# A change to a kernel

A Trainium2 kernel in raw Bass. Each change is traced through the code before it is run; then its result is given, and at the end why.

## The inputs

From the reference program:

~~~python
D_MODEL = 1024
BATCH = 1
SEQ = 1024
DEPTH = 2
GRID_W = 64
CTX_LEN = 256
N_MIXERS = 2
MIXER_MLA = 0
MIXER_CONV = 1
N_HEADS = 8
QK_NOPE = 128
QK_ROPE = 64
V_HEAD = 128
Q_LORA = 256
KV_LORA = 128
CONV_W = 3
D_FF = ((8 * D_MODEL + 3 * 256 - 1) // (3 * 256)) * 256
ROPE_THETA = 10000.0
NORM_EPS = 1e-6
Q_BLOCK = 128
ATTN_SCALE = 1.0 / math.sqrt(QK_NOPE + QK_ROPE)
N_MLA_LAYERS = (DEPTH + N_MIXERS - 1) // N_MIXERS
N_CONV_LAYERS = DEPTH // N_MIXERS
kernel_name = "hybrid_mla_shortconv_dit_block"
_drawn_inputs = setup_inputs
def setup_inputs(seed: int = 0) -> dict:
    key = jax.random.key(seed)
    ks = jax.random.split(key, 24)
    f32 = jnp.float32
    def nrm(k, shape, scale):
        return jax.random.normal(k, shape, f32) * scale
    def gain(k, shape):
        return 1.0 + 0.02 * jax.random.normal(k, shape, f32)
    d = D_MODEL
    return {
        "x": nrm(ks[0], (BATCH, SEQ, d), 1.0),
        "c": nrm(ks[1], (BATCH, d), 1.0),
        "ctx": nrm(ks[2], (BATCH, CTX_LEN, d), 1.0),
        "c_ctx": nrm(ks[3], (d,), 1.0),
        "ada_w": nrm(ks[4], (DEPTH, d, 6 * d), 0.5 * d ** -0.5),
        "ada_b": nrm(ks[5], (DEPTH, 6 * d), 0.02),
        "norm_mix": gain(ks[6], (DEPTH, d)),
        "norm_ffn": gain(ks[7], (DEPTH, d)),
        "mla_w_dq": nrm(ks[8], (N_MLA_LAYERS, d, Q_LORA), d ** -0.5),
        "mla_q_norm": gain(ks[9], (N_MLA_LAYERS, Q_LORA)),
        "mla_w_uq": nrm(ks[10], (N_MLA_LAYERS, Q_LORA, N_HEADS * (QK_NOPE + QK_ROPE)), Q_LORA ** -0.5),
        "mla_w_dkv": nrm(ks[11], (N_MLA_LAYERS, d, KV_LORA + QK_ROPE), d ** -0.5),
        "mla_kv_norm": gain(ks[12], (N_MLA_LAYERS, KV_LORA)),
        "mla_w_ukv": nrm(ks[13], (N_MLA_LAYERS, KV_LORA, N_HEADS * (QK_NOPE + V_HEAD)), KV_LORA ** -0.5),
        "mla_w_o": nrm(ks[14], (N_MLA_LAYERS, N_HEADS * V_HEAD, d), (N_HEADS * V_HEAD) ** -0.5),
        "conv_w_in": nrm(ks[15], (N_CONV_LAYERS, d, 3 * d), d ** -0.5),
        "conv_w": nrm(ks[16], (N_CONV_LAYERS, CONV_W, d), CONV_W ** -0.5),
        "conv_w_out": nrm(ks[17], (N_CONV_LAYERS, d, d), d ** -0.5),
        "ffn_w_gate": nrm(ks[18], (DEPTH, d, D_FF), d ** -0.5),
        "ffn_w_up": nrm(ks[19], (DEPTH, d, D_FF), d ** -0.5),
        "ffn_w_down": nrm(ks[20], (DEPTH, D_FF, d), D_FF ** -0.5),
        "final_norm": gain(ks[21], (d,)),
    }
def setup_inputs(seed=0):
    import zlib
    import numpy as np
    out = dict(_drawn_inputs(seed))
    spreads = {}
    factors = {'ctx': 6.91,
     'norm_mix': 4.946,
     'norm_ffn': 6.331,
     'mla_q_norm': 8.0,
     'mla_kv_norm': 8.0,
     'final_norm': 2.752}
    for name, (base, spread) in spreads.items():
        noise = np.random.default_rng([zlib.crc32(name.encode()), seed]).standard_normal(out[name].shape)
        drawn = base * np.exp(spread * noise) if base else spread * noise
        out[name] = __import__('jax').numpy.asarray(drawn.astype(out[name].dtype))
    for name, factor in factors.items():
        out[name] = (out[name] * factor).astype(out[name].dtype)
    return out
~~~

## The kernel

This version passes the check below. Parts that the changes do not touch are left out, as marked.

~~~python
from collections import defaultdict
from contextlib import ExitStack
import numpy as np
import concourse.bass as bass
from concourse import mybir
F32 = mybir.dt.float32
F32R = mybir.dt.float32r
ALU = mybir.AluOpType
ACT = mybir.ActivationFunctionType
AX_X = mybir.AxisListType.X
P = 128
D = 1024
# ... lines 13 to 15 left out
KD = D // P
# ... lines 17 to 23 left out
CONV_BLOCKS = D // (2 * P)
# ... lines 25 to 29 left out
N_PE_MOD = 2 * KD
N_ATT_MOD = 4 * KD
PRO_TILES = 4
W_KV, W_KR, W_Q0, W_Q1 = range(PRO_TILES)
MASK16 = [(p + 16) % 32 for p in range(32)]
COND = 32
SEL_BANK = (4, 5)
# ... lines 37 to 41 left out
    def add(self, name, k=1):
        self.n[name] += k
    def at(self, name, back=0):
# ... lines 45 to 66 left out
        group = gb + 2 if k >= 6 else gb + 1
# ... lines 68 to 76 left out
        group, at = (gb, k + 2) if k + 2 < KT else (gb + 1, k + 2 - KT)
# ... lines 78 to 135 left out
AFTER = [(mod_col(0, SHIFT2), 2), (mod_col(1, SHIFT1), 3), (mod_col(1, SHIFT2), 4)]
GATES = [mod_col(0, GATE1), mod_col(0, GATE2), mod_col(1, GATE1), mod_col(1, GATE2)]
A, B = 0, 1
def wo_at(n):
    return PRO_TILES + (0, 1, 2, 3, 4, 5, 8, 9)[n]
def f0_at(n):
    return PRO_TILES + (n + 6 if n < 2 else n + 8)
CONV_AT = PRO_TILES + 8 + 6 * FFN_BLOCKS
# ... lines 144 to 156 left out
        out.extend(((phase, blk, name, f), at, slot) for name, f, at, slot in tiles)
# ... lines 158 to 241 left out
def build(nc, x_t, ctx_t, cc, c_row, ada_pe, ada_rows, vec, consts, rope, head_w, stream, out_t):
    ctx = ExitStack()
# ... lines 244 to 249 left out
    ident = sb("ident", [P], F32, 0)
    ones = sb("ones", [P], F32, 512)
    mods = sb("mods", [96], F32, 1024)
    vecs = sb("vecs", [163], F32, 1408)
    ctx_mod = sb("ctx_mod", [16], F32, 2080)
    svec = sb("svec", [5, KD], F32, 2144)
    sel = sb("sel", [2], F32, 2336)
# ... lines 257 to 266 left out
    bias_sb = sb("bias_sb", [PRO_TILES, 2], F32, 2720)
# ... lines 268 to 285 left out
    ada_ring = sb("ada_ring", [8, D], F32, K0)
    rx = [sb("rxa", [HT], F32, K0 + 34816), sb("rxc", [TC], F32, K0 + 32768), sb("rxb", [HT], F32, H0 + 32768)]
    A0 = K0 + 45056
    pw = sb("pw", [PRO_TILES, D], F32, A0)
    sw_hi = sb("sw_hi", [PRO_TILES, D], F32R, A0 + 16384)
    sw_lo = sb("sw_lo", [PRO_TILES, D], F32R, A0 + 32768)
    cw_hi, cw_lo = sb("cw_hi", [2, D], F32R, A0 + 49152), sb("cw_lo", [2, D], F32R, A0 + 57344)
# ... lines 293 to 295 left out
    ada_row = sb("ada_row", [D], F32, R0 + 4096)
# ... lines 297 to 309 left out
    cond = sb("cond", [KD, COND], F32, X0 + 11264)
    one_col = sb("one_col", [COND], F32, X0 + 12288)
# ... lines 312 to 367 left out
        tile, part = {"A11": (0, 0), "S3": (0, 0), "A12": (0, 1), "S4": (0, 1), "A21": (1, 0), "S1": (1, 0),
                      "A22": (1, 1)}[name]
        return rq[:, 2 * mat + tile, part * HT:(part + 1) * HT]
    ps = ctx.enter_context(nc.psum_tensor("ps", [P, 8, 512], F32))
    flat = ps[:].rearrange("p b n -> p (b n)")
    def sem(name):
        return ctx.enter_context(nc.semaphore("s_" + name))
    in_small, in_ctx, in_tab, in_row = (sem(n) for n in ("in_small", "in_ctx", "in_tab", "in_row"))
    in_x = [sem(f"in_x{k}") for k in range(KD)]
    in_xh = [[sem(f"in_x{half}{n}") for n in range(2)] for half in "ab"]
    in_ada = [sem(f"in_ada{k}") for k in range(8)]
    in_raw = [sem("in_raw0"), sem("in_raw1")]
    in_pw = [sem(f"in_pw{n}") for n in range(PRO_TILES)]
    x_top, sw_top, sw_low, shift_set, bias_mm, kv_t, q_t, q_first = (
        sem(n) for n in "x_top sw_top sw_low shift_set bias_mm kv_t q_t q_first".split())
    ada_row_a, ada_row_v, ada_sel, bias_row_set, bias_sel, bias_set, x_sq, sq_mm, sq_row = (
        sem(n) for n in "ada_row_a ada_row_v ada_sel bias_row_set bias_sel bias_set x_sq sq_mm sq_row".split())
    in_mod = [sem("in_mod0"), sem("in_mod1")]
    in_head, out_done = sem("in_head"), sem("out_done")
    in_modf = sem("in_modf")
    const_set, silu_done, ada_mm, mod_set, mod_p, mod_c, mod_out, mod_used, sv_set = (
        sem(n) for n in "const_set silu_done ada_mm mod_set mod_p mod_c mod_out mod_used sv_set".split())
    sqd, sqa, st_sum, st_sd, st_dg, st_bc, st_rs, n_lo = (
        sem(n) for n in "sqd sqa st_sum st_sd st_dg st_bc st_rs n_lo".split())
    t_hi, t_lo, pj, dn, xe = (sem(n) for n in ("t_hi", "t_lo", "pj", "dn", "xe"))
    kv_sq, q_sq, kr_t, kr_sh, kr_rot, kv_done, kr_done, q_done, tok_t, tok_h, tok_done = (
        sem(n) for n in "kv_sq q_sq kr_t kr_sh kr_rot kv_done kr_done q_done tok_t tok_h tok_done".split())
    hw_h, hw_l, uv_h, uv_l, rg, ra, rd, s_mm, mx, ex, ri, pv, ol_r, ol_l, q_sh, q_rot, q_ready = (
        sem(n) for n in "hw_h hw_l uv_h uv_l rg ra rd s_mm mx ex ri pv ol_r ol_l q_sh q_rot q_ready".split())
    o_h, sil, gm, cs, zm, gl, fin = (sem(n) for n in ("o_h", "sil", "gm", "cs", "zm", "gl", "fin"))
    v = sem("v")
    wait_end = sem("wait_end")
    in_q = [sem(f"in_q{n}") for n in range(4)]
    in_dn = [sem("in_dn0"), sem("in_dn1")]
    op_h, op_l, op_sum, prod = sem("op_h"), sem("op_l"), sem("op_sum"), sem("prod")
    b_sum, b_h, b_l, b_set = sem("b_sum"), sem("b_h"), sem("b_l"), sem("b_set")
# ... lines 404 to 410 stand in the diff
    sq_end, fin_a, fin_p = sem("sq_end"), sem("fin_a"), sem("fin_p")
    sq_last = [tmp[0], tmp[1], ab[0], ab[1]]
    HALF = (slice(0, HT), slice(HT, T))
    ALL = slice(None)
    def acc_of(j):
        if j == J_XB:
            return rstd[0]
        if j in (J_MIX + 2, J_MIX + 6):
            return acc_a
        return acc[1 if j in (J_CTX, J_KVC, J_KVB, J_QB) else 0] if j < J_MIX else acc[j % 2]
    def sq_of(j, n):
        return (sq_a if j in (J_MIX + 2, J_MIX + 6) else sq)[n % 2]
    def rstd_of(j):
        if j <= J_XB:
            return rx[j]
        return rstd[1 if j in (J_KVC, J_KVB, J_QB) else 0] if j < J_MIX else rstd[j % 2]
    def squares_home(j, k):
        if j == J_CTX:
            return sq4[k % 4][:, TC * (k // 4):TC * (k // 4 + 1)]
        return sq4[k % 4][:]
    SOURCES = {"a": (x0[0], x0_hi[0], x0_lo[0], HT, 0), "ctx": (ctx_sb, ctx_hi, ctx_lo, TC, KD),
               "b": (x0[1], x0_hi[1], x0_lo[1], HT, 2 * KD)}
    def k_cols(t, first, end, k):
        return t[:, first:end, k * P:(k + 1) * P]
    def scaled(n, of):
        return (sw_hi[:, n, :], sw_lo[:, n, :]) if of == "lat" else (cw_hi[:, n, :], cw_lo[:, n, :])
    def bias_of(tile, of):
        return bias_sb[:, tile, of:of + 1]
# ... lines 439 to 461 left out
        return 3 * KD + 2 * KD * turn + KD * half + k + 1
    def cols_of(t, n, width):
        return t[:, n:n + width] if isinstance(n, int) else t[:, bass.ds(n, width)]
    block = ctx.enter_context(nc.Block())
    @block.sync
    def _(sp):
        C = Counts()
        def tile_in(n, k):
            if C.n["t_lo"] >= 2:
                sp.wait_ge(t_lo, C.at("t_lo", 1))
            sp.dma_start(raw[k][:], tile_of(stream, n)).then_inc(in_raw[k], 16)
            C.add("t_lo")
        def ada_in(group, n):
            if group:
                sp.wait_ge(ada_mm, n // 4 + 1)
            sp.dma_start(ada_ring[:, n, :], ada_pe[KD * (1 - group) + n]).then_inc(in_ada[n], 16)
        def x_half_in(half):
            for n in range(2):
                ks = slice(4 * n, 4 * n + 4)
                sp.dma_start(x0[half][:, ks, :], x_view[:, ks, HALF[half]]).then_inc(in_xh[half][n], 16)
        sp.dma_start(ident[:], consts[:, 0:P]).then_inc(in_small, 16)
        sp.dma_start(cc_sb[:].rearrange("p k j -> p (k j)"), cc).then_inc(in_small, 16)
        sp.dma_start(ones[:], consts[:, P:2 * P]).then_inc(in_small, 16)
        sp.dma_start(vecs[:], vec).then_inc(in_small, 16)
        x_view = x_t.rearrange("(k p) t -> p k t", p=P)
# ... lines 487 to 493 stand in the diff
            ada_in(1, n)
        x_half_in(1)
        sp.dma_start(tab[:].rearrange("p a t -> p (a t)"), rope).then_inc(in_tab, 16)
        def head_in(n):
            sp.wait_ge(uv_l, C.at("uv_l"))
            sp.dma_start(hraw[:], tile_of(head_w, n)).then_inc(in_head, 16)
            C.add("uv_l")
        def mod_in(n, k):
            sp.wait_ge(mod_p, C.at("mod_p", 1))
            sp.dma_start(mod_raw[:, k, :], tile_of(ada_rows, n)).then_inc(in_mod[k], 16)
            C.add("mod_p")
        sp.wait_ge(pj, 4)
        sp.dma_start(hraw[:], head_w[0]).then_inc(in_head, 16)
        C.add("uv_l")
        sp.wait_ge(pj, 6)
        sp.dma_start(row_a[:], c_row.partition_broadcast(P)).then_inc(in_row, 16)
        for k in range(2):
            sp.dma_start(mod_raw[:, k, :], ada_rows[k]).then_inc(in_mod[k], 16)
        C.add("mod_p", 2)
        head_in(1)
        with sp.Fori(0, PASSES) as i:
            C.enter(i, {"uv_l": 2, "mod_p": 8})
            for j in range(2):
                head_in(i * 2 + (2 + j))
                for k in range(4):
# ... lines 519 to 522 left out
        def stream_in(first, end):
            for n in range(first, end):
# ... lines 525 to 610 left out
    def _(pe):
# ... lines 612 to 632 left out
                    last = nc.tensor.matmul(ps[:, bank, t:t + 1], part[:, t * P:(t + 1) * P], ones[:, 0:1],
                                            start=n == 0, stop=n == len(parts) - 1)
            last.then_inc(st_sum, 1)
        def square_rounds(j, bank, first, end):
            for k in range(first, end):
                pe.wait_ge(x_sq, KD * j + k + 1)
                at = COND * (k % 4)
                nc.tensor.matmul(ps[at:at + COND, bank, 0:job_cols(j)], one_col[:], squares_home(j, k),
                                 start=k < 4, stop=k >= 4).then_inc(sq_mm, 1)
        def job_bcast(j):
            pe.wait_ge(st_dg, j + 1)
            if j >= 1:
                pe.wait_ge(st_rs, j)
            for t in range(job_cols(j) // P):
                last = nc.tensor.matmul(ps[:, job_banks(j)[1], t * P:(t + 1) * P], ones[:], diag[:, t, :],
                                        start=True, stop=True)
            last.then_inc(st_bc, 1)
        def ada_rounds(group, bank):
            for part in range(2):
                ada_round(group, part, bank)
        def ada_round(group, part, bank):
            for n in range(4 * part, 4 * part + 4):
                pe.wait_ge(in_ada[n], 16 * (group + 1))
            for k in range(KD):
                j = k % 4
# ... lines 658 to 663 stand in the diff
            for m in range(KD):
                last = nc.tensor.matmul(ps[:, SEL_BANK[group], 2 * m:2 * m + 2], ada_row[:, m * P:(m + 1) * P], sel[:],
                                        start=True, stop=True)
            last.then_inc(ada_sel, 1)
        def bias_rounds(bank):
            pe.wait_ge(shift_set, 1)
            for k in range(KD):
                j = k % 4
                last = nc.tensor.matmul(ps[COND * j:COND * (j + 1), bank, :], cond[:, k, :],
                                        k_cols(pw, 0, PRO_TILES, k), start=k < 4, stop=k >= 4)
            last.then_inc(bias_mm, 1)
        def bias_select():
            pe.wait_ge(bias_row_set, 1)
            for n in range(PRO_TILES):
                last = nc.tensor.matmul(ps[:, SEL_BANK[1], 2 * n:2 * n + 2],
                                        bias_row[:, n * P:(n + 1) * P], sel[:], start=True, stop=True)
            last.then_inc(bias_sel, 1)
        def project(tile, bank, of, hooks=()):
            _, hi, lo, cols, first = SOURCES[of]
# ... lines 683 to 689 stand in the diff
                for at, what, *args in hooks:
                    if at == k and k < KD - 1:
                        what(*args)
            last.then_inc(pj, 1)
            for at, what, *args in hooks:
                if at == KD - 1:
                    what(*args)
# ... lines 697 to 707 stand in the diff
        job_sum(J_CTX)
        project(W_KV, 2, "ctx")
        pe.wait_ge(q_t, 2)
        project(W_KR, 3, "ctx", ((0, ada_select, 1), (1, square_rounds, J_XB, 1, 0, 4), (5, job_bcast, J_CTX)))
        project(W_KV, 0, "a", ((0, bias_rounds, 4), (4, square_rounds, J_XB, 1, 4, KD), (KD - 1, bias_select)))
        pe.wait_ge(sq_row, J_XB + 1)
        project(W_KR, 1, "a", ((0, job_sum, J_XB), (3, job_bcast, J_XB), (5, job_sum, J_QA)))
        def tiles_ready(phase, blk, name, f):
            if phase == "conv" and blk == 0 and name != "out":
                pe.wait_ge(cv_l, CONV_FIRST.index((name, f)) + 1)
                return
            pe.wait_ge(t_lo, TILE_N[phase, blk, name, f] + 1)
        kinds = []
        def ring(kind):
            if len(kinds) >= 2:
                if kinds[-2] in SPLIT_KINDS:
                    pe.wait_ge(rd, C.at("rd", int(kinds[-1] in SPLIT_KINDS)))
                else:
                    pe.wait_ge(ra, C.at("ra", 1))
            kinds.append(kind)
            C.add("ra")
            if kind in SPLIT_KINDS:
                C.add("rd")
            return 5 + (len(kinds) - 1) % 2
        def scores_part(group, n):
# ... lines 733 to 776 left out
        def out_part(d, m):
# ... lines 778 to 785 left out
            low = wo_lo if pair_n == 0 else w_lo
            for f in range(4):
# ... lines 788 to 792 left out
                last = nc.tensor.matmul(out, low[w], hi, start=False, stop=f == 3)
# ... lines 794 to 799 left out
        def item(kind, gb, k, last_pass=False):
            if kind == "S":
                return scores_part(gb, k)
            if kind == "T":
# ... lines 804 to 806 left out
                for j in range(4):
                    last = nc.tensor.transpose(ps[:, bank, j * P:(j + 1) * P],
                                               pbuf[:, 4 * (gb % 2) + j, k * P:(k + 1) * P], ident[:])
# ... lines 810 to 846 left out
        project(W_KV, 2, "b", ((1, job_bcast, J_QA), (2, job_sum, J_KVC), (5, job_bcast, J_KVC)))
        pe.wait_ge(kr_t, 1)
        project(W_KR, 3, "b", ((0, job_sum, J_KVA), (3, job_bcast, J_KVA)))
# ... lines 850 to 854 left out
        project(W_Q0, 3, "b", ((4, job_bcast, J_KVB),))
        project(W_Q1, 4, "b")
# ... lines 857 to 860 left out
        for b in TOK_ORDER:
            for t in range(min(4, KT - 4 * b)):
                last = nc.tensor.transpose(ps[:, 5 + b, t * P:(t + 1) * P],
                                           kvf[:, (4 * b + t) * P:(4 * b + t + 1) * P], ident[:])
# ... lines 865 to 1030 left out
        def conv(turn, job_b, job_a):
            for blk in range(CONV_BLOCKS):
                first, end = blk == 0, blk == CONV_BLOCKS - 1
                for e, (name, half, f) in enumerate(CONV_E):
                    tiles_ready("conv", blk, name, f)
                    if e >= 4 or not first:
# ... lines 1037 to 1044 left out
                    for k in range(KD):
# ... lines 1046 to 1048 left out
                        if first and e == 3 and k == 1:
                            job_sum(job_b)
                        if first and e == 4 and k == 1:
# ... lines 1052 to 1057 left out
                down_late(D_CONV + 2 * blk + 1, GL_CONV + 4 * blk + 3, job_a if end else None,
                          job_a if end else None)
# ... lines 1060 to 1088 left out
        for bank in (4, 5):
# ... lines 1090 to 1093 left out
    def _(act):
# ... lines 1095 to 1105 left out
            nc.scalar.activation(dst, src, ACT.Square).then_inc(sqd, 1)
        def job_sqrt(j):
            n = job_cols(j) // P
            act.wait_ge(st_sum, j + 1)
            if j >= 1:
                act.wait_ge(st_dg, j)
            nc.scalar.activation(sd[:, 0:n], ps[:, job_banks(j)[0], 0:n], ACT.Sqrt, bias=eps_c[:, 0:1],
                                 scale=1.0 / job_n(j)).then_inc(st_sd, 1)
        def job_out(j):
            act.wait_ge(st_bc, j + 1)
            copy(rstd_of(j)[:, 0:job_cols(j)], ps[:, job_banks(j)[1], 0:job_cols(j)]).then_inc(st_rs, 1)
        def tile_hi(dst, k, *free):
            C.add(f"in_raw{k}", 16)
            act.wait_ge(in_raw[k], C.at(f"in_raw{k}"))
            for sem_value in free:
                act.wait_ge(*sem_value)
            copy(dst, raw[k][:]).then_inc(t_hi, 1)
        def squares_tops(j, of, first=0, end=KD):
            full, hi, _, cols, _ = SOURCES[of]
            for k in range(first, end):
                n = KD * j + k
                act.wait_ge(in_ctx if of == "ctx" else in_xh["ab".index(of)][k // 4], 16)
                if k >= 4 and j != J_CTX:
                    act.wait_ge(sq_mm, n - 3)
                nc.scalar.activation(squares_home(j, k), full[:, k, :], ACT.Square).then_inc(x_sq, 1)
                copy(hi[:, k, :], full[:, k, :]).then_inc(x_top, 1)
# ... lines 1132 to 1146 stand in the diff
            act.wait_ge(st_sum, {J_KVC: J_CTX, J_KVA: J_QA, J_KVB: J_KVC}[j] + 1)
            nc.scalar.activation(acc_of(j)[:, 0:job_cols(j)], kvf[:, at:at + job_cols(j)], ACT.Square,
                                 bias=bias_of(W_KV, of), scale=1.0).then_inc(kv_sq, 1)
        def q_squares(j):
            act.wait_ge(q_t, 2 if j == J_QA else 4)
            act.wait_ge(st_sum, (J_XA if j == J_QA else J_KVB) + 1)
            nc.scalar.activation(acc_of(j)[:], tmp[0][:], ACT.Square, bias=bias_of(W_Q0, 0), scale=1.0)\
                .then_inc(q_sq, 1)
            nc.scalar.activation(sq[0][:], tmp[1][:], ACT.Square, bias=bias_of(W_Q1, 0), scale=1.0).then_inc(q_sq, 1)
        entries = [0]
        def ring_out(kind, k, gb, par, group_n):
            bank = 5 + entries[0] % 2
            entries[0] += 1
            C.add("rg")
            act.wait_ge(rg, C.at("rg"))
            if kind == "W":
                copy(wa_hi[:].rearrange("p k n -> p (k n)"), ps[:, bank, 0:QK * P]).then_inc(ra, 1)
            elif kind == "Q":
                copy(qa[par][0][:, HALF[k]], ps[:, bank, :]).then_inc(ra, 1)
            elif kind == "R":
                if k == 0 and (C.i is not None or C.n["q_ready"]):
                    act.wait_ge(q_ready, C.at("q_ready"))
                if k == 0:
                    C.add("q_ready")
                copy(qsb[k][:], ps[:, bank, :]).then_inc(ra, 1)
# ... lines 1172 to 1180 left out
        def top(phase, blk, name, f, *free):
# ... lines 1182 to 1185 left out
        def prepare(what, n, half=None):
            if what == "wo":
                top("out", 0, "wo", n, (q_ready, HEADS))
# ... lines 1189 to 1200 left out
            nc.scalar.activation(pbuf[:, buf, :], flat[:, TK * (j % 2):TK * (j % 2 + 1)], ACT.Exp,
                                 bias=nmax[:, j % 2:j % 2 + 1], scale=SCALE, accum_out=rsum[:, buf:buf + 1])\
                .then_inc(ex, 1)
        def item(kind, gb, k, group_n=0):
            if kind == "X":
                exp_tile(gb, k)
            elif kind in RING_KINDS:
                ring_out(kind, k, gb, head_parity(gb), group_n)
            elif kind == "HW":
                head_hi()
            elif kind == "UV":
                value_hi(head_parity(gb))
        def group(gb, last_pass, group_n):
            for kind, turn, k in group_script(gb, last_pass):
                item(kind, turn, k, group_n)
                if kind == "PV":
                    if last_pass and (gb, k) in PREP:
                        prepare(*PREP[gb, k])
        def mods_to_place(i):
            C.add("mod_p", 8)
            act.wait_ge(mod_p, C.at("mod_p"))
            copy(cols_of(mods, i * 8 + N_PE_MOD, 8), mod_new[:]).then_inc(mod_out, 1)
            C.add("mod_out")
        act.wait_ge(in_small, 64)
        act.wait_ge(const_set, 1)
# ... lines 1226 to 1237 stand in the diff
        job_sqrt(J_CTX)
        squares_tops(J_XB, "b", 4, KD)
        job_out(J_CTX)
        act.wait_ge(bias_mm, 1)
        copy(bias_row[:], ps[:, 4, :]).then_inc(bias_row_set, 1)
        square_row(J_XB, 1)
        item("HW", -3, 0)
        item("UV", -3, 0)
        act.wait_ge(bias_set, 1)
        job_sqrt(J_XB)
        q_squares(J_QA)
        kv_squares(J_KVC, T, 1, 1)
        job_out(J_XB)
        job_sqrt(J_QA)
        kv_squares(J_KVA, 0, 2, 0)
        item("W", -3, 0)
        job_out(J_QA)
        job_sqrt(J_KVC)
        job_out(J_KVC)
        job_sqrt(J_KVA)
        kv_squares(J_KVB, HT, 3, 0)
        act.wait_ge(q_done, 2)
        job_out(J_KVA)
        item("R", -3, 0)
        job_sqrt(J_KVB)
# ... lines 1263 to 1267 left out
        nc.scalar.activation(warm, eps_c[:, 0:1], ACT.Sqrt).then_inc(warmed, 1)
        for at, b in enumerate(TOK_ORDER):
# ... lines 1270 to 1274 left out
        for entry in FIRST_ITEMS:
            item(*entry)
            if entry == QUERY_B_SUM:
                job_sqrt(J_QB)
                act.wait_ge(warmed, 1)
                nc.scalar.activation(warm, eps_c[:, 0:1], ACT.Exp).then_inc(warmed, 1)
# ... lines 1281 to 1297 left out
        def h_top_of(turn, half, k):
            shift, _ = AFTER[turn]
            act.wait_ge(h_mul, KD * (2 * turn + half) + k + 1)
            nc.scalar.activation(h[0][:, k, HALF[half]], tmp[k % 2][:], ACT.Identity,
                                 bias=mods[:, shift + k:shift + k + 1], scale=1.0).then_inc(h_top, 1)
# ... lines 1303 to 1307 left out
        def h_full_of(turn, k):
            shift, _ = AFTER[turn]
            act.wait_ge(h_mul, KD * (2 * turn + B) + k + 1)
            nc.scalar.activation(b_full[k // KH][:, k % KH, :], tmp[k % 2][:], ACT.Identity,
                                 bias=mods[:, shift + k:shift + k + 1], scale=1.0).then_inc(b_set, 1)
# ... lines 1313 to 1402 left out
        def ffn_wino(phase, turn, d_before, jobs_b, jobs_a):
            s0 = 0 if phase == "f0" else WINO
            for f in range(2):
                top(phase, 0, "down", f, (dn, 8 * d_before + 8))
# ... lines 1407 to 1437 left out
        def final(jobs_b):
# ... lines 1439 to 1447 left out
            for m in range(KD - 2, KD):
                nc.scalar.mul(x[:, m, HALF[B]], x[:, m, HALF[B]],
# ... lines 1450 to 1469 left out
        def conv(turn, jobs_b, jobs_a):
            for blk in range(CONV_BLOCKS):
                first, end = blk == 0, blk == CONV_BLOCKS - 1
                d = D_CONV + 2 * blk
                for f in range(2):
                    top("conv", blk, "out", f, (dn, 8 * d))
                gate_out(blk, "c", A, 0)
                gate_out(blk, "b", A, 0)
                if first:
                    job_sqrt(jobs_b)
                gate_out(blk, "c", A, 1)
                if first:
# ... lines 1482 to 1487 left out
                if not end:
                    top("conv", blk + 1, "c", 0, free)
                    top("conv", blk + 1, "x", 0, free)
                else:
                    top("f1", 0, "gate", 0, free)
                    top("f1", 0, "up", 0, free)
                gate_out(blk, "c", B, 1)
                free = (pj, conv_pj(blk, "x", B, 1))
                if not end:
                    top("conv", blk + 1, "c", 1, free)
                    gate_out(blk, "b", B, 0)
                    top("conv", blk + 1, "x", 1, free)
                    top("conv", blk + 1, "b", 0, (pj, conv_pj(blk, "b", B, 0)))
                    gate_out(blk, "b", B, 1)
                    top("conv", blk + 1, "b", 1, (pj, conv_pj(blk, "b", B, 1)))
                    continue
                top("f1", 0, "gate", 1, free)
                gate_out(blk, "b", B, 0)
                top("f1", 0, "up", 1, free)
# ... lines 1507 to 1517 left out
        for n in range(4, 6):
            top("out", 0, "wo", n)
# ... lines 1520 to 1524 left out
        for n in range(6, 8):
            top("out", 0, "wo", n)
# ... lines 1527 to 1529 left out
        for f in range(2):
            top("f0", 0, "gate", f)
            top("f0", 0, "up", f)
# ... lines 1533 to 1538 left out
        act.wait_ge(sv_set, 1)
# ... lines 1540 to 1551 left out
    def _(dve):
        C = Counts()
        def own(ins):
            ins.then_inc(v, 1)
            C.add("v")
            dve.wait_ge(v, C.at("v"))
        def lo_part(dst, full, hi):
            return nc.vector.tensor_tensor(dst, full, hi.bitcast(F32), ALU.subtract)
        def job_diag(j):
            n = job_cols(j) // P
            dve.wait_ge(st_sd, j + 1)
            own(nc.vector.reciprocal(rr[:, 0:n], sd[:, 0:n]))
            if j >= 1:
                dve.wait_ge(st_bc, j)
            nc.vector.tensor_tensor(diag[:, 0:n, :], ident[:].unsqueeze(1).broadcast_to([P, n, P]),
                                    rr[:, 0:n].unsqueeze(2).broadcast_to([P, n, P]), ALU.mult).then_inc(st_dg, 1)
        def tile_lo(dst, hi, k):
            C.add("t_hi")
            dve.wait_ge(t_hi, C.at("t_hi"))
            lo_part(dst, raw[k][:], hi).then_inc(t_lo, 1)
        own(nc.vector.memset(eps_c[:], EPS))
        own(nc.vector.memset(one_col[:], 0.0))
        own(nc.vector.memset(one_col[:, 0:1], 1.0))
        nc.vector.memset(cond[:], 0.0).then_inc(const_set, 1)
        def scale_vec(row, mod_scale, w):
            return nc.vector.scalar_tensor_tensor(out=svec[:, row, :], in0=mod_scale, scalar=1.0,
                                                  in1=norm_w[:, w * KD:(w + 1) * KD], op0=ALU.add, op1=ALU.mult)
        def lows(of, first, end):
            full, hi, lo, _, at = SOURCES[of]
            for k in range(first, end):
# ... lines 1582 to 1592 stand in the diff
            nc.vector.tensor_copy(ada_row[:, HT:D], ps[:, bank, :]).then_inc(ada_row_v, 1)
        def ada_picked(group):
# ... lines 1595 to 1601 stand in the diff
            dve.wait_ge(st_rs, x_job + 1)
            return nc.vector.tensor_tensor(dst, ps[:, bank, 0:n], rx[x_job][:, 0:n], ALU.mult)
        def latents(j, at, of):
            part = kvf[:, at:at + job_cols(j)]
            dve.wait_ge(st_rs, j + 1)
            own(nc.vector.tensor_scalar(part, part, bias_of(W_KV, of), kvn_w, ALU.add, ALU.mult))
            own(nc.vector.tensor_tensor(part, part, rstd_of(j)[:, 0:job_cols(j)], ALU.mult))
            own(nc.vector.tensor_copy(ckv_hi[:, at:at + job_cols(j)], part))
            own(lo_part(ckv_lo[:, at:at + job_cols(j)], part, ckv_hi[:, at:at + job_cols(j)]))
            nc.vector.memset(mx_raw[:], 0.0).then_inc(kv_done, 1)
        def keys_in(n, bank, x_job, n_pj, of):
            cols = job_cols(x_job)
            part = rsb[n % 2][:, 0:cols]
            if n:
                by_rstd(part, bank, x_job, n_pj).then_inc(kr_t, 1)
            dve.wait_ge(kr_t, n + 1)
            own(nc.vector.tensor_scalar(part, part, bias_of(W_KR, of), None, ALU.add))
            if n:
                nc.vector.stream_shuffle(rsh[n % 2][:], rsb[n % 2][:], MASK16).then_inc(kr_sh, 1)
                if n == 2:
                    dve.wait_ge(kr_sh, 2)
        def keys_out(n, at, cols):
            if n == 1:
                dve.wait_ge(kr_rot, 1)
            own(nc.vector.tensor_copy(kr_hi[:, at:at + cols], rsb[n % 2][:, 0:cols]))
            lo_part(kr_lo[:, at:at + cols], rsb[n % 2][:, 0:cols], kr_hi[:, at:at + cols]).then_inc(kr_done, 1)
        def queries(j, half, parts=range(QK)):
            dve.wait_ge(st_rs, j + 1)
            for k in parts:
                own(nc.vector.tensor_scalar(tmp[k][:], tmp[k][:], bias_of(W_Q0 + k, 0), qn_w[:, k:k + 1], ALU.add,
# ... lines 1632 to 1655 left out
        def rope_done(k, par, first):
# ... lines 1657 to 1660 left out
            low = q[64:128, HALF[k]]
            last = lo_part(low, qsb[k][64:128, :], low)
            if k == 0 and first:
# ... lines 1664 to 1668 left out
        def to_x(d, m, gate):
# ... lines 1670 to 1673 left out
            nc.vector.scalar_tensor_tensor(out=x[:, m, HALF[half]], in0=ps[:, out_bank(d, m), :],
                                           scalar=mods[:, gate + m:gate + m + 1], in1=x[:, m, HALF[half]],
                                           op0=ALU.mult, op1=ALU.add).then_inc(xe, 1)
        def low(phase, blk, name, f):
# ... lines 1678 to 1685 left out
        def prepare(what, n, half=None):
            if what == "wo":
                low("out", 0, "wo", n)
            else:
                split_head(n, half)
        def mods_ready():
            first = slice(N_PE_MOD, N_PE_MOD + N_ATT_MOD - 8)
            dve.wait_ge(mod_out, HEADS // 2 - 1)
            own(nc.vector.tensor_tensor(mods[:, first], mods[:, first], adab[:, first], ALU.add))
            scale_vec(2, mods[:, mod_col(0, SCALE2):mod_col(0, SCALE2) + KD], 1).then_inc(sv_set, 1)
# ... lines 1696 to 1703 left out
        def row_max(j):
            C.add("s_mm")
            dve.wait_ge(s_mm, C.at("s_mm"))
            own(nc.vector.tensor_reduce(mx_raw[:, j % 2:j % 2 + 1], flat[:, TK * (j % 2):TK * (j % 2 + 1)], AX_X,
# ... lines 1708 to 1710 left out
        def row_inverse(gb):
            C.add("ex", 4)
            dve.wait_ge(ex, C.at("ex"))
            first = 4 * (gb % 2)
            own(nc.vector.reciprocal(rinv[:, first:first + 4], rsum[:, first:first + 4]))
            nc.vector.tensor_tensor(inv_diag[:], ident[:].unsqueeze(1).broadcast_to([P, 4, P]),
                                    rinv[:, first:first + 4].unsqueeze(2).broadcast_to([P, 4, P]), ALU.mult)\
# ... lines 1718 to 1745 left out
        def mod_row(gb, k):
            n = 2 * gb + k
            C.add(f"in_mod{k}", 16)
            dve.wait_ge(in_mod[k], C.at(f"in_mod{k}"))
            if n == 0 and (C.i is not None or C.n["mod_out"]):
                dve.wait_ge(mod_out, C.at("mod_out"))
            nc.vector.scalar_tensor_tensor(out=mod_raw[:, k, :], in0=mod_raw[:, k, :], scalar=1.0, in1=row_a[:],
                                           op0=ALU.mult, op1=ALU.mult, accum_out=mod_new[:, n:n + 1])\
                .then_inc(mod_p, 1)
        def group(gb, last_pass):
            for kind, turn, k in group_script(gb, last_pass):
                if kind == "PV":
                    if k in MOD_AT:
                        mod_row(gb, MOD_AT[k])
                    if last_pass and (gb, k) in PREP:
                        prepare(*PREP[gb, k])
                    if last_pass and gb == 3 and 2 <= k:
                        to_x(D_OUT, k - 2, GATES[0])
                    if last_pass and (gb, k) == (2, 8):
                        mods_ready()
                item(kind, turn, k)
                if last_pass and (kind, gb, k) == ("PV", 3, KT - 1):
                    value_split()
        lows("a", 0, KD)
        job_diag(J_XA)
# ... lines 1771 to 1784 stand in the diff
        job_diag(J_CTX)
        both = ada_picked(1)
        own(nc.vector.tensor_tensor(cond[:, :, 0], both[:, 0, :], adab[:, 0:KD], ALU.add))
        nc.vector.tensor_tensor(cond[:, :, 1], both[:, 1, :], adab[:, 0:KD], ALU.add).then_inc(shift_set, 1)
        lows("b", 4, KD)
        dve.wait_ge(pj, 4)
        by_rstd(kvf[:, T:TK], 2, J_CTX, 3).then_inc(kv_t, 1)
        by_rstd(rsb[0][:, 0:TC], 3, J_CTX, 4).then_inc(kr_t, 1)
        item("HW", -3, 0)
        item("UV", -3, 0)
        own(nc.vector.memset(olat_hi[:].bitcast(F32), 0.0))
        nc.vector.memset(olat_lo[:].bitcast(F32), 0.0).then_inc(ol_l, 1)
        for t in uv[1]:
            own(nc.vector.memset(t[:].bitcast(F32), 0.0))
        by_rstd(kvf[:, 0:HT], 0, J_XA, 5).then_inc(kv_t, 1)
        dve.wait_ge(bias_sel, 1)
        nc.vector.tensor_copy(bias_sb[:].rearrange("p n j -> p (n j)"),
                              ps[:, SEL_BANK[1], 0:2 * PRO_TILES]).then_inc(bias_set, 1)
        dve.wait_ge(bias_set, 1)
        job_diag(J_XB)
        keys_in(0, 3, J_CTX, 4, 1)
        keys_out(0, T, TC)
        job_diag(J_QA)
        keys_in(1, 1, J_XA, 6, 0)
        item("W", -3, 0)
        job_diag(J_KVC)
# ... lines 1811 to 1832 left out
        for at, b in enumerate(TOK_ORDER):
# ... lines 1834 to 1855 left out
        def h_scaled(turn, half, k):
            _, row = AFTER[turn]
            if k >= 2:
                dve.wait_ge(n_lo, n_lo_at(turn, half, k - 2))
            nc.vector.scalar_tensor_tensor(out=tmp[k % 2][:], in0=x[:, k, HALF[half]], scalar=svec[:, row, k:k + 1],
                                           in1=rstd[half][:], op0=ALU.mult, op1=ALU.mult).then_inc(h_mul, 1)
        def h_low(turn, half, k):
            shift, _ = AFTER[turn]
            dve.wait_ge(h_top, KD * (2 * turn + half) + k + 1)
            nc.vector.scalar_tensor_tensor(out=h[1][:, k, HALF[half]], in0=tmp[k % 2][:],
                                           scalar=mods[:, shift + k:shift + k + 1], in1=h[0][:, k, HALF[half]].bitcast(F32),
                                           op0=ALU.add, op1=ALU.subtract).then_inc(n_lo, 1)
        def h_chunks(turn, half, first, end):
            for k in range(first, end):
# ... lines 1870 to 1889 left out
        def mod_row_f(n):
            dve.wait_ge(in_modf, 16 * (n + 1))
            nc.vector.scalar_tensor_tensor(out=mod_raw_f[:], in0=mod_raw_f[:], scalar=1.0, in1=row_f[:],
                                           op0=ALU.mult, op1=ALU.mult, accum_out=mods[:, 48 + n:49 + n])\
# ... lines 1894 to 1941 left out
        def b_low(phase, name):
            top, low = operand_b[name]
            dve.wait_ge(b_h, 4 * turn_of(phase) + ("T2", "T3", "T1", "T4").index(name) + 1)
            lo_part(low, operand_full[name], top).then_inc(b_l, 1)
# ... lines 1946 to 1977 left out
        def row_f_at(s, n):
            for row in ROWS_OF.get(s, ())[n:n + 1]:
                mod_row_f(row)
# ... lines 1981 to 2092 left out
        def ffn_wino(phase, turn, gate, job_b, job_a):
            s0 = 0 if phase == "f0" else WINO
            for f in range(2):
                low(phase, 0, "down", f)
# ... lines 2097 to 2113 left out
            for s in range(s0, s0 + WINO):
                wino_block(s, gate, job_a)
                if s == WINO - 2:
                    dve.wait_ge(modf_c, N_F0_MOD)
                    own(nc.vector.tensor_tensor(mods[:, 48:96], mods[:, 48:96], adab[:, 48:96], ALU.add))
                    scale_vec(3, mods[:, mod_col(1, SCALE1):mod_col(1, SCALE1) + KD], 2).then_inc(sv_set, 1)
                    scale_vec(4, mods[:, mod_col(1, SCALE2):mod_col(1, SCALE2) + KD], 3).then_inc(sv_set, 1)
        def conv_start(turn, gate):
            d = down_at(WINO - 1) + 3
            dve.wait_ge(sv_set, 3)
# ... lines 2124 to 2175 left out
        def conv(turn, gate, job_b, job_a):
            for f in range(2):
                own(nc.vector.memset(zb[f][:], 0.0))
            for blk in range(CONV_BLOCKS):
                first, end = blk == 0, blk == CONV_BLOCKS - 1
                d_a, d_b = D_CONV + 2 * blk, D_CONV + 2 * blk + 1
                for f in range(2):
                    low("conv", blk, "out", f)
                product(blk, A, 0)
                if first:
# ... lines 2186 to 2190 left out
                if not end:
                    low("conv", blk + 1, "c", 0)
                    low("conv", blk + 1, "x", 0)
                else:
                    low("f1", 0, "gate", 0)
                    low("f1", 0, "up", 0)
# ... lines 2197 to 2201 left out
                if not end:
                    low("conv", blk + 1, "c", 1)
                else:
                    low("f1", 0, "gate", 1)
# ... lines 2206 to 2211 left out
                if not end:
                    low("conv", blk + 1, "x", 1)
                else:
                    low("f1", 0, "up", 1)
                for m in range(5, KD):
                    to_x(d_a, m, gate)
                if not end:
                    low("conv", blk + 1, "b", 0)
                gated(blk, B, 1)
                if not end:
                    for m in range(4):
                        to_x(d_b, m, gate)
                    low("conv", blk + 1, "b", 1)
# ... lines 2225 to 2238 left out
        own(nc.vector.tensor_tensor(mods[:, rest], mods[:, rest], adab[:, rest], ALU.add))
# ... lines 2240 to 2244 left out
        for n in range(4, 6):
            low("out", 0, "wo", n)
# ... lines 2247 to 2249 left out
        low("out", 0, "wo", 6)
        to_x(D_OUT + 1, 6, GATES[0])
        low("out", 0, "wo", 7)
# ... lines 2253 to 2257 left out
        for f in range(2):
            low("f0", 0, "gate", f)
            low("f0", 0, "up", f)
# ... lines 2261 to 2267 left out
        dve.wait_ge(sv_set, 1)
# ... lines 2269 to 2329 left out
def kernel(x, c, ctx, c_ctx, ada_w, ada_b, norm_mix, norm_ffn, mla_w_dq, mla_q_norm, mla_w_uq, mla_w_dkv,
# ... lines 2331 to 2380 left out
    arrays = {
        "x_t": np.asarray(x)[0].T, "ctx_t": np.asarray(ctx)[0].T, "cc": cc, "c_row": np.asarray(c)[0],
# ... lines 2383 to 2392 left out
~~~

## The check

Each version is built for the chip and then run in the instruction-level simulator with its race detector on. The run must end, and the outputs must be finite and agree with the reference within bounds. A version can fail by a data race, a semaphore race, a deadlock, NaN or inf, wrong values, a read of memory that it has not written, or a refusal by the build. The simulator fills memory that was never written with NaN and refuses most reads of bytes that still belong to an earlier tile.

## Change 1, to the kernel above

~~~diff
--- before.py
+++ after.py
@@ -404,7 +404,7 @@
     part_1, part_in, corner_act, corner_full, corner_top, dn_h, dn_l = (
         sem(n) for n in "part_1 part_in corner_act corner_full corner_top dn_h dn_l".split())
     in_cv, cv_h, cv_l = [sem(f"in_cv{n}") for n in range(6)], sem("cv_h"), sem("cv_l")
-    warmed = sem("warmed")
+    warmed, sv_ctx, sel_set = sem("warmed"), sem("sv_ctx"), sem("sel_set")
     gp = sem("gp")
     modf_c = sem("modf_c")
     h_mul, h_top = sem("h_mul"), sem("h_top")
@@ -487,7 +487,7 @@
         x_half_in(0)
         for n in range(KD):
             ada_in(0, n)
-        for n in range(PRO_TILES):
+        for n in (W_Q0, W_Q1, W_KV, W_KR):
             sp.dma_start(pw[:, n, :], stream[n]).then_inc(in_pw[n], 16)
         sp.dma_start(ctx_sb[:], ctx_t.rearrange("(k p) t -> p k t", p=P)).then_inc(in_ctx, 16)
         for n in range(KD):
@@ -658,6 +658,22 @@
                 last = nc.tensor.matmul(ps[COND * j:COND * (j + 1), bank + part, :], cond[:, k, :],
                                         k_cols(ada_ring, 4 * part, 4 * part + 4, k), start=k < 4, stop=k >= 4)
             last.then_inc(ada_mm, 1)
+        def ada_tiles(part, bank):
+            for n in range(4 * part, 4 * part + 4):
+                pe.wait_ge(in_ada[n], 16)
+                for k in range(KD):
+                    j = k % 4
+                    last = nc.tensor.matmul(ps[COND * j:COND * (j + 1), bank + part, (n % 4) * P:(n % 4 + 1) * P],
+                                            cond[:, k, :], ada_ring[:, n, k * P:(k + 1) * P], start=k < 4, stop=k >= 4)
+            last.then_inc(ada_mm, 1)
+        def ada_select_half(part):
+            pe.wait_ge(sel_set, 1)
+            pe.wait_ge(ada_row_v if part else ada_row_a, 1)
+            for m in range(4 * part, 4 * part + 4):
+                last = nc.tensor.matmul(ps[:, SEL_BANK[0], 2 * m:2 * m + 2], ada_row[:, m * P:(m + 1) * P], sel[:],
+                                        start=True, stop=True)
+            if part:
+                last.then_inc(ada_sel, 1)
         def ada_select(group):
             pe.wait_ge(ada_row_a, group + 1)
             pe.wait_ge(ada_row_v, group + 1)
@@ -683,7 +699,7 @@
             w_top, w_low = scaled(tile, "ctx" if of == "ctx" else "lat")
             for k in range(KD):
                 pe.wait_ge(n_lo, first + k + 1)
-                pe.wait_ge(sw_low, (KD if of == "ctx" else 0) + k + 1)
+                pe.wait_ge(sw_low, (2 * KD if of == "ctx" else KD if tile in (W_KV, W_KR) else 0) + k + 1)
                 w = slice(k * P, (k + 1) * P)
                 last = mm3(ps[:, bank, 0:cols], (w_top, w_low), (ALL, w), (hi, lo), (ALL, k, ALL),
                            k == 0, k == KD - 1)
@@ -697,11 +713,12 @@
         pe.wait_ge(in_small, 64)
         pe.wait_ge(silu_done, 1)
         square_rounds(J_XA, 0, 0, KD)
-        ada_round(0, 0, 2)
+        ada_tiles(0, 2)
         job_sum(J_XA)
-        ada_round(0, 1, 2)
+        ada_select_half(0)
+        ada_tiles(1, 2)
+        ada_select_half(1)
         job_bcast(J_XA)
-        ada_select(0)
         project(W_Q0, 0, "a")
         project(W_Q1, 1, "a", ((6, square_rounds, J_CTX, 2, 0, KD),))
         ada_rounds(1, 4)
@@ -1132,15 +1149,16 @@
         def square_row(j, bank):
             act.wait_ge(sq_mm, KD * (j + 1))
             copy(acc_of(j)[:, 0:job_cols(j)], ps[:, bank, 0:job_cols(j)]).then_inc(sq_row, 1)
-        def scaled_tops(of):
-            top, row, end = (sw_hi, 1, PRO_TILES) if of == "lat" else (cw_hi, 0, 2)
-            act.wait_ge(sv_set, 1)
-            for n in range(end):
+        def scaled_tops(of, first, end):
+            top, row = (sw_hi, 1) if of == "lat" else (cw_hi, 0)
+            act.wait_ge(sv_set if of == "lat" else sv_ctx, 1)
+            for n in range(first, end):
                 act.wait_ge(in_pw[n], 16)
             for k in range(KD):
-                nc.scalar.mul(k_cols(top, 0, end, k), k_cols(pw, 0, end, k), svec[:, row, k:k + 1]).then_inc(sw_top, 1)
+                nc.scalar.mul(k_cols(top, first, end, k), k_cols(pw, first, end, k), svec[:, row, k:k + 1])\
+                    .then_inc(sw_top, 1)
         def ada_row_out(group, bank):
-            act.wait_ge(ada_mm, 2 * group + 2)
+            act.wait_ge(ada_mm, 2 * group + (2 if group else 1))
             copy(ada_row[:, 0:HT], ps[:, bank, :]).then_inc(ada_row_a, 1)
         def kv_squares(j, at, n, of):
             act.wait_ge(kv_t, n)
@@ -1226,12 +1244,13 @@
         nc.scalar.activation(cond[:, :, 0:2], cc_sb[:], ACT.Silu).then_inc(silu_done, 1)
         squares_tops(J_XA, "a")
         square_row(J_XA, 0)
+        ada_row_out(0, 2)
         job_sqrt(J_XA)
-        ada_row_out(0, 2)
+        scaled_tops("lat", W_Q0, PRO_TILES)
         job_out(J_XA)
-        scaled_tops("lat")
+        scaled_tops("lat", W_KV, W_Q0)
         squares_tops(J_CTX, "ctx")
-        scaled_tops("ctx")
+        scaled_tops("ctx", W_KV, W_Q0)
         square_row(J_CTX, 2)
         squares_tops(J_XB, "b", 0, 4)
         ada_row_out(1, 4)
@@ -1582,11 +1601,13 @@
                 dve.wait_ge(x_top, at + k + 1)
                 lo_part(lo[:, k, :], full[:, k, :], hi[:, k, :]).then_inc(n_lo, 1)
         def scaled_lows(of, first, end):
-            top, low, row, n, at = ((sw_hi, sw_lo, 1, PRO_TILES, 0) if of == "lat" else (cw_hi, cw_lo, 0, 2, KD))
-            for k in range(first, end):
+            top, low, row = (sw_hi, sw_lo, 1) if of == "lat" else (cw_hi, cw_lo, 0)
+            at = 2 * KD if of == "ctx" else 0 if first == W_Q0 else KD
+            for k in range(KD):
                 dve.wait_ge(sw_top, at + k + 1)
-                nc.vector.scalar_tensor_tensor(out=k_cols(low, 0, n, k), in0=k_cols(pw, 0, n, k),
-                                               scalar=svec[:, row, k:k + 1], in1=k_cols(top, 0, n, k).bitcast(F32),
+                nc.vector.scalar_tensor_tensor(out=k_cols(low, first, end, k), in0=k_cols(pw, first, end, k),
+                                               scalar=svec[:, row, k:k + 1],
+                                               in1=k_cols(top, first, end, k).bitcast(F32),
                                                op0=ALU.mult, op1=ALU.subtract).then_inc(sw_low, 1)
         def ada_row_out(group, bank):
             dve.wait_ge(ada_mm, 2 * group + 2)
@@ -1595,7 +1616,8 @@
             dve.wait_ge(ada_sel, group + 1)
             return ps[:, SEL_BANK[group], 0:2 * KD].rearrange("p (m j) -> p j m", j=2)
         dve.wait_ge(in_small, 64)
-        own(nc.vector.tensor_reduce(sel[:], ident[:].rearrange("p (j n) -> p n j", n=COND)[:, 0:2, :], AX_X, ALU.add))
+        nc.vector.tensor_reduce(sel[:], ident[:].rearrange("p (j n) -> p n j", n=COND)[:, 0:2, :], AX_X, ALU.add)\
+            .then_inc(sel_set, 1)
         def by_rstd(dst, bank, x_job, n_pj):
             n = job_cols(x_job)
             dve.wait_ge(pj, n_pj)
@@ -1771,14 +1793,16 @@
         ada_row_out(0, 3)
         both = ada_picked(0)
         own(nc.vector.tensor_tensor(mods[:, KD:2 * KD], both[:, 0, :], adab[:, KD:2 * KD], ALU.add))
+        scale_vec(1, mods[:, KD:2 * KD], 0).then_inc(sv_set, 1)
         own(nc.vector.tensor_tensor(ctx_mod[:, KD:2 * KD], both[:, 1, :], adab[:, KD:2 * KD], ALU.add))
-        own(scale_vec(0, ctx_mod[:, KD:2 * KD], 0))
-        scale_vec(1, mods[:, KD:2 * KD], 0).then_inc(sv_set, 1)
+        scale_vec(0, ctx_mod[:, KD:2 * KD], 0).then_inc(sv_ctx, 1)
         dve.wait_ge(sv_set, 1)
-        scaled_lows("lat", 0, KD)
+        scaled_lows("lat", W_Q0, PRO_TILES)
+        scaled_lows("lat", W_KV, W_Q0)
         lows("ctx", 0, KD)
         by_rstd(tmp[0][:], 0, J_XA, 1).then_inc(q_t, 1)
-        scaled_lows("ctx", 0, KD)
+        dve.wait_ge(sv_ctx, 1)
+        scaled_lows("ctx", W_KV, W_Q0)
         by_rstd(tmp[1][:], 1, J_XA, 2).then_inc(q_t, 1)
         lows("b", 0, 4)
         ada_row_out(1, 5)
~~~

### Trace

1. Hunks, in diff order.
   - Semaphores `sv_ctx` and `sel_set` are added.
   - SP loads `pw` in the order 2, 3, 0, 1, with `in_pw[n]` per tile.
   - PE gains `ada_tiles` (banks 2 and 3, `ada_ring`, `cond`, `ada_mm`) and `ada_select_half` (bank 4, `ada_row`, `sel`, `ada_sel`).
   - `project` changes its `sw_low` counts.
   - The PE prologue order changes: selection now precedes `job_bcast(J_XA)`.
   - ACT `scaled_tops` takes a tile range. `ada_row_out(0, ...)` waits for `ada_mm` 1 and moves above `job_sqrt(J_XA)`. `scaled_tops("lat", ...)` is split around `job_out(J_XA)`.
   - DVE `scaled_lows` takes a tile range. `sel` loses `own` and signals `sel_set`.
   - DVE `scale_vec(1)` comes before the context row, and `scale_vec(0)` signals `sv_ctx`.

2. The `pw` load order. Does any reader depend on the order of the four DMAs? `scaled_tops` waits `in_pw[n]` 16 for `range(first, end)`: tiles 2 and 3 in the first call, 0 and 1 in the second, 0 and 1 for ctx. The DVE reads of `pw` follow `sw_top` increments of the same range. `bias_rounds` reads all four on PE after `shift_set`, which DVE raises after both lat calls of `scaled_lows`. Each tile has its own semaphore, so order does not matter.

3. `ada_tiles` arithmetic. The old moving operand was `k_cols(ada_ring, 4 * part, 4 * part + 4, k)`, so output column (n%4)*128+c takes `ada_ring[:, n, k*128+c]`. The new code writes `(n % 4) * P:(n % 4 + 1) * P` from `ada_ring[:, n, k * P:(k + 1) * P]`. For n=0 these are columns 0 to 127, for n=3 or 7 columns 384 to 511. The values are the same.

4. Do repeated `start=True` matmuls in one bank destroy sums? For n=0, k=0..3 start on quadrants 0 to 3 and k=4..7 add to the same quadrants. At n=1, k=0 clears the bits of bank 2, quadrant 0. The Trainium skill's PSUM page says that such a matmul clears the bits of the whole bank in the quadrants written, not the data, and harms only a group still open there. Tile n=0 is finished in every quadrant by k=7, before n=1 begins. At n=1, k=4 adds only to columns 128 to 255, whose bits k=0 set. After n=3 all 512 columns hold complete sums. `cond` has 32 columns, so all 128 partitions are written.

5. The ring refill. `ada_in(1, n)` waits `ada_mm` at n//4+1. `ada_mm` reaches 1 on the last matmul of part 0 (tiles 0 to 3 read) and 2 on that of part 1 (tiles 4 to 7). PE matmuls complete in program order, so the DMA cannot overwrite a tile still being read.

6. Early `ada_row_out(0, 2)`. ACT waits `ada_mm` 1 and copies bank 2 while PE writes bank 3 in `ada_tiles(1, 2)`, so the banks differ. DVE's copy of bank 3 still waits for 2. For group 1 ACT's expression gives 4, as before. Does the copy fall before something that used `ada_row`'s bytes? `job_sum(J_XA)` may now still be reading `acc[0]`, whose address is in a left-out line, as are other buffers around `R0`. Nothing printed shows an overlap.

7. `ada_select_half`. Half 0 reads `ada_row` columns 0 to 511 after `ada_row_a` 1; half 1 reads 512 to 1023 after `ada_row_v` 1. Outputs are columns 0 to 7 and 8 to 15 of bank 4, `ada_sel` rising only after half 1. DVE reads bank 4 after `ada_sel` 1, and PE next writes bank 4 in `ada_rounds(1, 4)`. That comes after `project(W_Q0)`, which waits on `sw_low`, raised after both `own` reads of `both` have finished. Read and rewrite are ordered.

8. Does half 0 now collide with `job_sqrt(J_XA)`, since `ada_row_a` no longer follows it? That needs `job_banks(J_XA)[0]` to be 4; `job_banks` is left out. Banks 0 to 5 are taken by projections, ada sums and selections in this stretch, including ones near `job_bcast(J_CTX)` and `job_sum(J_XB)`; this suggests 6 and 7. No printed line shows a conflict.

9. `sel`. Dropping `own` removes a DVE wait and its count in `C` together, so later `own` values agree. The DVE itself does not read `sel` again in the printed lines. PE waits `sel_set` 1 before its first use, and `ada_select(1)` and `bias_select` follow on PE. The write precedes every read.

10. Deadlock? PE runs squares, tiles part 0 (`ada_mm` 1), `job_sum` (after ACT's `square_row`), half 0 (`ada_row_a` 1, which needs only `ada_mm` 1), tiles part 1 (`ada_mm` 2), half 1, then `job_bcast`. DVE does `job_diag(J_XA)` after `job_sqrt`, which needs `job_sum`, then `ada_row_out(0, 3)`. `job_sqrt` does not wait on half 1, so half 1's `ada_row_v` comes. DVE then raises `sv_set`. ACT's first `scaled_tops` waits `sv_set`, which does not depend on `job_out`. `job_out` needs `st_bc` 1, which PE gives after half 1 and `st_dg` 1. No cycle.

11. `sw_top` and `sw_low` counts. ACT order is Q (1 to 8), KV/KR lat (9 to 16), ctx (17 to 24). DVE offsets are `0 if first == W_Q0` (W_Q0 is 2), `KD` = 8, and `2 * KD` = 16: first trip waits 1, 9, 17, last 8, 16, 24. `sw_low` rises in the same order. `project` waits k+1 for W_Q0 and W_Q1, 8+k+1 for lat W_KV and W_KR, 16+k+1 for ctx. For k=7 these are 8, 16, 24, the exact completion of the needed chunk. The later "b" projections use the same thresholds, already met.

12. Circularity across DVE and PE: DVE does both lat lows, `lows("ctx")`, then `by_rstd(tmp[0], 0, J_XA, 1)` waiting `pj` 1. `project(W_Q0, "a")` needs `sw_low` 8 only, so it finishes. `lows("ctx")` needs ACT's `squares_tops(J_CTX)`, which does not wait on `sq_mm` for `J_CTX`. The hook in `project(W_Q1)` at k=6 waits `x_sq` 16, raised there. It writes bank 2, whose earlier ACT read precedes those squares in ACT's FIFO, well ahead of them. This closes.

13. `svec`. Row 1 is written after `own` on `mods`, and `sv_set` 1 gates both ACT and DVE readers. Row 0 is written after `own` on `ctx_mod`; `sv_ctx` gates ACT in `scaled_tops("ctx", ...)` and DVE by `dve.wait_ge(sv_ctx, 1)`. `sv_set` still gets one increment here, so later waits such as `sv_set` 3 keep their meaning.

14. Semaphore number: the printed names come to about 150 with the two added, under the 256 on the core, of which some are reserved. Operand shapes are subranges of legal ones: `cw_hi` has two tiles and the ctx range is 0 to 2.

15. Weighing: no fault follows from the printed lines. The riskiest new access is the early selection with half of `ada_row`, closed by `pe.wait_ge(ada_row_v if part else ada_row_a, 1)` and the `sel_set` wait. What remains open is the unseen address of `acc[0]` and the unseen `job_banks`. The forecast is a pass.

Verdict before the run: it passes the check (chance of passing: 86 in 100).

### Result

The version passed the check. It also gave the right result on a Trainium2 chip.

## Why change 1 passed

A near version failed with a data race:

~~~text
RaceCondition: Single-core race (core 0)
READ(sel_55) without proper synchronization with prior op WRITE(sel_55) which is DVE instruction #5, but this READ is only synchronized with DVE instructions through #4.
Prior Instruction I-15694 : DVE TensorReduce wait:S[s_in_small]>=64 out=[dt.float32@sel_55_set:[[2, 128], [1, 2]]] in=[dt.float32@ident_49_set:[[128, 128], [1, 2], [32, 4]]] op=AluOpType.add axis=AxisListType.X  update:S[s_v]++1
[cut]
~~~

From that version to this one:

~~~diff
--- before.py
+++ after.py
@@ -405,5 +405,5 @@
         sem(n) for n in "part_1 part_in corner_act corner_full corner_top dn_h dn_l".split())
     in_cv, cv_h, cv_l = [sem(f"in_cv{n}") for n in range(6)], sem("cv_h"), sem("cv_l")
-    warmed, sv_ctx = sem("warmed"), sem("sv_ctx")
+    warmed, sv_ctx, sel_set = sem("warmed"), sem("sv_ctx"), sem("sel_set")
     gp = sem("gp")
     modf_c = sem("modf_c")
@@ -668,4 +668,5 @@
             last.then_inc(ada_mm, 1)
         def ada_select_half(part):
+            pe.wait_ge(sel_set, 1)
             pe.wait_ge(ada_row_v if part else ada_row_a, 1)
             for m in range(4 * part, 4 * part + 4):
@@ -1616,5 +1617,6 @@
             return ps[:, SEL_BANK[group], 0:2 * KD].rearrange("p (m j) -> p j m", j=2)
         dve.wait_ge(in_small, 64)
-        own(nc.vector.tensor_reduce(sel[:], ident[:].rearrange("p (j n) -> p n j", n=COND)[:, 0:2, :], AX_X, ALU.add))
+        nc.vector.tensor_reduce(sel[:], ident[:].rearrange("p (j n) -> p n j", n=COND)[:, 0:2, :], AX_X, ALU.add)\
+            .then_inc(sel_set, 1)
         def by_rstd(dst, bank, x_job, n_pj):
             n = job_cols(x_job)
~~~

The place most easily broken was the first half of the selection. `ada_select_half(0)` multiplies by `sel[:]`, which DVE writes with a `tensor_reduce`. In the kernel before the change, `ada_select` waited for `ada_row_v` as well as `ada_row_a`; the DVE copy behind `ada_row_v` comes after the `own` wait on the reduction, so that wait also covered `sel`. Half 0 waits only for ACT's `ada_row_a`, which says nothing about DVE's reduction.

The near version had exactly that: its half 0 lacked `pe.wait_ge(sel_set, 1)`, and the reduction only raised `v`, on which DVE alone waits in the printed lines. The message names the write, I-15694, with `update:S[s_v]++1`, as DVE instruction #5, and says the read is synchronized only through #4. It does not print the reader; likely it is the half 0 matmul. Four DVE memsets precede the reduction, the fourth raising `const_set`; that fits #4.

In this version the reduction raises `sel_set` and PE waits for it before both halves. The rule is in the code and the message: a reader on another engine must be synchronized with the writer's engine through the write itself, as by the wait on `sel_set` here or by the old one on `ada_row_v`, whose copy comes after the reduction. The skill page likewise says engines synchronize only through semaphores.

The trace in hindsight. The forecast was right. Step 9 decided it: PE waits `sel_set` before its first use of `sel`; it did not say that the old `ada_row_v` wait had covered `sel`.

Step 12 is true but short in "The hook in `project(W_Q1)` at k=6 waits `x_sq` 16, raised there": `pe.wait_ge(x_sq, KD * j + k + 1)` runs over eight chunks, so with `J_CTX` 1, the index of the `TC`-wide entry of `rx`, it waits 9 to 16, and 16 is the last of these.

Step 6 is false in "copies bank 2 while PE writes bank 3 in `ada_tiles(1, 2)`": on PE, `ada_select_half(0)` waits for `ada_row_a` 1 and stands before `ada_tiles(1, 2)`, so ACT's copy of bank 2 has finished by then.

Step 8 rested on left-out `job_banks` and a guess at 6 and 7; the rest of step 6 on unseen addresses. The pass leaves no race reported there by the simulator; the correct chip result shows no visible harm in that run. Steps 3, 4, 7 and 11 recount correctly.

To carry over. When a matmul is split so that its first half waits on fewer semaphores, check each operand, small constants included, for a writer that only the dropped wait ordered.
